# A change to a kernel

A Trainium2 kernel in raw Bass. Each change is traced through the code before it is run; then its result is given, and at the end why.

## The inputs

From the reference program:

~~~python
D_MODEL = 1024
BATCH = 1
SEQ = 512
DEPTH = 2
GRID_W = 64
CTX_LEN = 256
CONV_W = 512
CONV_K = 31
CONV_GROUPS = 8
RWKV_W = D_MODEL - CONV_W
HEAD = 64
N_HEADS = RWKV_W // HEAD
DECAY_RANK = 64
ICLR_RANK = 64
GATE_RANK = 160
SHIFT_K = 3
CONV_IN = 2 * CONV_W
RWKV_IN = 3 * RWKV_W + DECAY_RANK + ICLR_RANK + GATE_RANK
IN_COLS = CONV_IN + RWKV_IN
D_FF = -(-8 * D_MODEL // (3 * 256)) * 256
RMS_EPS = 1e-6
LN_EPS = 1e-5
GN_EPS = 64e-5
DECAY_SCALE = 0.606531
DEPTH_2 = 1
HEAD_DIM = 64
GQA_HEADS = 8
GQA_KV_HEADS = 2
GQA_GROUP = GQA_HEADS // GQA_KV_HEADS
DIFF_HEADS = 4
DIFF_V_DIM = 2 * HEAD_DIM
MIX_WIDTH = GQA_HEADS * HEAD_DIM + DIFF_HEADS * DIFF_V_DIM
A_Q_COLS = GQA_HEADS * HEAD_DIM
A_KV_COLS = GQA_KV_HEADS * HEAD_DIM
B_QK_COLS = DIFF_HEADS * 2 * HEAD_DIM
B_V_COLS = DIFF_HEADS * DIFF_V_DIM
QKV_COLS = A_Q_COLS + 2 * A_KV_COLS + 2 * B_QK_COLS + B_V_COLS
Q_BLOCK = 128
ROPE_THETA = 10000.0
N_EXPERTS = 32
TOP_K = 4
D_FF_2 = D_MODEL
SWIGLU_LIMIT = 7.0
def setup_inputs(seed=0):
    out = dict(first_inputs(seed))
    for name, value in second_inputs(seed + 1).items():
        if name != "x":
            out[name + "_2"] = value
    return out
def setup_inputs(seed=0):
    import zlib
    import numpy as np
    out = dict(_drawn_inputs(seed))
    spreads = {}
    factors = {'norm1_g': 3.325,
     'norm2_g': 4.054,
     'conv_b': 4.714,
     'cnorm_g': 6.199,
     'cnorm_b': 6.209,
     'decay_up': 3.767,
     'gn_g': 7.01,
     'gn_b': 6.611,
     'g_attn_2': 4.298,
     'gqa_q_norm_2': 8.0,
     'gqa_k_norm_2': 8.0,
     'diff_lambda_2': 2.799,
     'diff_subln_2': 3.944,
     'b_router_2': 17.981,
     'b_in_2': 8.0,
     'b_out_2': 25.687,
     'g_ffn_2': 2.785}
    for name, (base, spread) in spreads.items():
        noise = np.random.default_rng([zlib.crc32(name.encode()), seed]).standard_normal(out[name].shape)
        drawn = base * np.exp(spread * noise) if base else spread * noise
        out[name] = __import__('jax').numpy.asarray(drawn.astype(out[name].dtype))
    for name, factor in factors.items():
        out[name] = (out[name] * factor).astype(out[name].dtype)
    return out
~~~

## The kernel

This version passes the check below. Parts that the changes do not touch are left out, as marked.

~~~python
import numpy as np
from contextlib import ExitStack, contextmanager
import concourse.bass as bass
from concourse import mybir
F32 = mybir.dt.float32
U32, I32, F32R = mybir.dt.uint32, mybir.dt.int32, mybir.dt.float32r
ALU = mybir.AluOpType
ACT = mybir.ActivationFunctionType
AX_X = mybir.AxisListType.X
P = 128
DM = 1024
KT = DM // P
SEQ, CTX = 512, 256
GRID_W, GRID_R = 64, 8
GAP = 15
XO = CTX + GAP
W = XO + SEQ
TAPS = 31
PADW = GAP + W + GAP
FT = 22
RING = 4
SLOT = 2048
C = 64
# ... lines 24 to 26 left out
KEYS = CTX + SEQ
TK, TQ = KEYS // P, SEQ // P
NE, TOPK, CAP = 32, 4, P
ROUNDS = SEQ // CAP
EXPERT_SLOTS = 12
EXPERT_RING, HIGHS = 6, 5
OUT_SPLIT = 2
DOWN_SPLIT = 16
SPLIT_SLOTS = KT + OUT_SPLIT
# ... lines 36 to 41 stand in the diff
LAYER_VECS = [("ada_b", 48), ("norm1", 8), ("norm2", 8), ("k_k", 4), ("k_a", 4), ("r_k", 4), ("gn_g", 4),
# ... lines 43 to 78 left out
def input_steps(layer):
    n, turn = 0, None
    for slot in range(12):
# ... lines 82 to 90 left out
            yield "mod", mod_groups(layer)[i // 4], i % 4
        if i % 4 == 3:
            turn = mod_groups(layer)[i // 4]
    yield "turn", turn, None
EARLY_TAPS = 40
# ... lines 96 to 101 stand in the diff
    def value(self, sem, n):
        return n if self.turn is None else self.turn * self.per[sem] + n
    def next(self, sem, more=1):
        self.seen[sem] = self.seen.get(sem, 0) + more
        return self.value(sem, self.seen[sem])
# ... lines 107 to 109 left out
    def loop(self, eng, loops, per):
# ... lines 111 to 124 left out
        for sem in set(self.seen) | set(per):
            n = self.seen.get(sem, 0) - start.get(sem, 0)
            assert n == per.get(sem, 0), (sem, n, per.get(sem, 0))
            self.seen[sem] = start.get(sem, 0) + n * turns
class Results:
# ... lines 130 to 132 left out
    def pair(self, owner):
        self.n[owner] += 1
        self.tile += 1
        return (self.tile - 1) % 4
    def place(self, owner):
        j = self.pair(owner)
        stands = self.last.get(j, (None, 0))
        self.last[j] = (owner, self.n[owner])
        return (j,) + stands
NCHUNK = CS + XS
NL = len(LEVELS)
# ... lines 144 to 156 left out
def build(nc, ins, out):
    ctx = ExitStack()
    with ctx:
        def sb(name, cols, parts=P):
# ... lines 161 to 167 left out
        xt, xt_high = (t.rearrange("p (k w) -> p k w", k=KT) for t in sb_split("xt", KT * W))
        ht, ht_low = (t.rearrange("p (k w) -> p k w", k=KT) for t in sb_split("ht", KT * W))
        ring, ring_low = (t.rearrange("p (s c) -> p s c", s=RING) for t in sb_split("ring", RING * SLOT))
        vec = sb("vec", NV)
        con = sb("con", NC)
        mod = [sb(f"mod{b}", 96).rearrange("p (q k c) -> p q k c", q=6, k=KT) for b in range(2)]
        gain = [sb(f"gain{b}", 32).rearrange("p (h k c) -> p h k c", h=2, k=KT) for b in range(2)]
        rs = sb("rs", W)
        mark, junk = sb("mark", 1), sb("junk", 1)
        ahead, ahead_parts = sb_split("ahead", 4 * 512)
        work, work_parts = sb_split("work", 12 * W + 4 * W + 4 * W + 4 * PADW + 4 * W + 4450)
# ... lines 179 to 196 left out
        ht_high = work_parts[:, (FT + 4) * 768:(FT + 4) * 768 + KT * W].rearrange("p (k w) -> p k w", k=KT)
        w_high = ahead_parts.rearrange("p (h k c) -> p h k c", h=2, k=KT)
# ... lines 199 to 205 left out
        at = [0]
        def carve(n):
            at[0] += n
            assert at[0] <= work.shape[1], at[0]
            return work[:, at[0] - n:at[0]]
        con2 = carve(NC2)
        q_buf = carve(8 * SEQ).rearrange("p (k c) -> p k c", k=8)
# ... lines 213 to 225 stand in the diff
        y_bias_parts = work_parts[:, at[0] - TQ * DM:at[0]]
        glu, lin, sig, act = carve(DM), carve(DM), carve(DM), carve(DM)
        b_raw = work[0:2 * NE, at[0] - 4 * DM:at[0] - 2 * DM]
# ... lines 229 to 249 left out
        expv, rank_j, place = (carve(TQ * TOPK).rearrange("p (t j) -> p t j", t=TQ) for _ in range(3))
# ... lines 251 to 258 left out
        psum = ctx.enter_context(nc.psum_tensor("psum", [P, 8 * 512], F32))[:, :].rearrange("p (b c) -> p b c", b=8)
# ... lines 260 to 262 left out
        def Cn(name, rows=P):
            o, c = COFF[name]
            return con[0:rows, o:o + c]
        def C2(name):
            o, c = C2OFF[name]
            return con2[:, o:o + c]
# ... lines 269 to 274 left out
        slot_loaded = [sem(f"slot_loaded{i}") for i in range(RING)]
        slot_used = sem("slot_used")
        ready = {o: sem(f"product_ready_{o}") for o in ("dve", "act")}
        freed = {o: sem(f"product_read_{o}") for o in ("dve", "act")}
        dve_chain = sem("dve_chain")
        cond_ready = sem("cond_ready")
        cond_spread = sem("cond_spread")
# ... lines 282 to 287 left out
        h_ready = sem("h_ready")
# ... lines 289 to 316 left out
        restored = sem("restored")
# ... lines 318 to 321 left out
        con2_in = sem("con2_in")
        ctx2_in = sem("ctx2_in")
        lam_exp = sem("lam_exp")
        lam_ready = sem("lam_ready")
        attention_free = sem("attention_free")
        qk_normed = sem("qk_normed")
        roped = sem("roped")
        maxed = sem("maxed")
        prob_ready = sem("prob_ready")
        head_sq = sem("head_sq")
# ... lines 332 to 371 left out
        in_w_high = sem("in_w_high")
        in_w_low = sem("in_w_low")
# ... lines 374 to 406 left out
        def cs(t):
            return t[..., 0:CTX]
        def in_ready(layer):
            n, at_product = {"act": 0, "dve": 0}, []
            for step, i, h in input_steps(layer):
# ... lines 412 to 415 left out
                else:
                    owner = "dve" if i in (2, 3, 6, 7) else "act"
                    n[owner] += 1
                    at_product.append((owner, n[owner]))
            return at_product
# ... lines 421 to 426 stand in the diff
            return (lambda t: t) if with_ctx else xs
# ... lines 428 to 433 left out
        def halves(j):
            return psum[:, 2 * j, :], psum[:, 2 * j + 1, 0:CTX]
        def pairs4(t):
            return t.rearrange("p (k c) -> p k c", k=4)
        GROUPS, GROUP_PROB, UNITS, n_map = [], [], [], 0
# ... lines 439 to 446 left out
        for head, qt, maps in GROUPS:
            GROUP_PROB.append(n_map % 6)
            n_map += len(maps)
        def attention_steps():
            for u in range(len(UNITS) + 3):
                if u < len(UNITS):
                    yield "scores", u
                if 3 <= u and GROUPS[UNITS[u - 3][0]][1] == TQ - 1:
                    yield "weigh", u - 3
                if 2 <= u < len(UNITS) + 2:
                    yield "turn_over", u - 2
        def heads(t):
            return t.rearrange("p (g k c) -> p g k c", g=2, k=4)
# ... lines 460 to 462 left out
        def unit(i, n=1):
# ... lines 464 to 543 left out
        def _(pool):
# ... lines 545 to 547 left out
            for rows in (htok_rows, sum_rows):
                pool.dma_start(rows[SEQ:SEQ + P, :], ins["blank"]).then_inc(blank_in, 16)
            for k in range(KT):
                pool.wait_ge(x_tile, KT + k + 1)
                pool.dma_start(xt_rows[:, W * k:W * k + W], xt[:, k, :]).then_inc(spilled, 16)
# ... lines 553 to 561 stand in the diff
            for t in range(TQ):
# ... lines 563 to 609 left out
        def _(pe):
            w = Counts()
            banks = Results()
            slot = [0]
            used_up = [0]
            row_filled = [0]
            def matmul(*args, **kwargs):
                mm = pe.matmul(*args, **kwargs)
                if used_up[0]:
                    mm.then_inc(slot_used, used_up[0])
                    used_up[0] = 0
                return mm
            def take_slot():
                n = slot[0]
                slot[0] += 1
                pe.wait_ge(slot_loaded[n % RING], 16 * (n // RING + 1))
                return ring[:, n % RING, :]
            def skip_slot():
                slot[0] += 1
            def product(owner, terms, with_ctx=True, rows=P, used=0, with_x=True):
                j, stands, n_stands = banks.place(owner)
                if stands:
                    pe.wait_ge(freed[stands], n_stands)
                px, pc = halves(j)
                n = len(terms)
                for i, (lhs, rhs) in enumerate(terms):
                    if with_x:
                        mm = matmul(px[0:rows], lhs, xs(rhs), start=(i == 0), stop=(i == n - 1))
                if with_ctx:
                    for i, (lhs, rhs) in enumerate(terms):
                        mm = matmul(pc[0:rows], lhs, cs(rhs), start=(i == 0), stop=(i == n - 1))
                mm.then_inc(ready[owner], 1)
                used_up[0] += used
            def mod_slot(wide):
                wt = take_slot().rearrange("p (k c) -> p k c", k=KT)
                j, stands, n_stands = banks.place("act")
                if stands:
                    pe.wait_ge(freed[stands], n_stands)
                for k in range(KT):
                    r = slice(32 * (k % 4), 32 * (k % 4) + 32)
                    mm = matmul(psum[r, 2 * j, 0:256], wide[:, k, :], wt[:, k, :], start=(k < 4), stop=(k >= 4))
                mm.then_inc(ready["act"], 1)
                used_up[0] += 1
                row_filled[0] = banks.n["act"]
            def mod_turn(q, rows):
                pe.wait_ge(freed["act"], row_filled[0])
                j, stands, n_stands = banks.place("act")
                if stands:
                    pe.wait_ge(freed[stands], n_stands)
                for k in range(KT):
                    mm = matmul(psum[:, 2 * j, 2 * k:2 * k + 2], rows[:, q % 2, 128 * k:128 * k + 128], Cn("quarters"), start=True, stop=True)
                mm.then_inc(ready["act"], 1)
# ... lines 662 to 1012 left out
            for layer in range(2):
# ... lines 1014 to 1023 left out
                mean_square(layer == 0, "mix")
# ... lines 1025 to 1075 stand in the diff
                for step, u in attention_steps():
                    unit = UNITS[u]
                    head, qt, maps = GROUPS[unit[0]]
                    if step == "scores":
                        shared = len(unit) == 2
# ... lines 1081 to 1083 left out
                        for kind, tile, key, r in maps:
                            j, stands, n_stands = banks.place("act")
# ... lines 1086 to 1093 left out
                        for half in range(2 if shared else 0):
                            for j, (kind, tile, key, r) in zip(places, maps):
# ... lines 1096 to 1099 left out
                                else:
# ... lines 1101 to 1110 stand in the diff
                            mm.then_inc(ready["act"], 1)
                            turned[n] = banks.n["act"]
                    else:
                        pe.wait_ge(freed["act"], turned[unit[-1]])
                        j, stands, n_stands = banks.place("act")
# ... lines 1116 to 1290 left out
        def _(dve):
# ... lines 1292 to 1306 left out
            def spread_conditions(blocks, wide):
                dve.memset(wide, 0.0).then_inc(dve_chain, 1)
                dve.wait_ge(dve_chain, w.next(dve_chain))
                for i, b in enumerate(blocks):
                    ins = dve.tensor_copy(wide[:, i, :, 0:2], condv[b])
                ins.then_inc(cond_spread, 1)
                dve.wait_ge(cond_spread, w.next(cond_spread))
# ... lines 1314 to 1319 left out
            def norm(which, layer, with_ctx, final=None, counted=False):
# ... lines 1321 to 1323 left out
                for k in range(KT):
                    if final:
                        stt(xs(xt[:, k, :]), xs(xt[:, k, :]), V(final, k), xs(rs), ALU.mult, ALU.mult).then_inc(x_tile, 1)
                        continue
# ... lines 1328 to 1339 stand in the diff
            def clear_pads():
                dve.memset(work[:, 0:16 * W].rearrange("p (k w) -> p k w", k=16)[:, :, CTX:XO], 0.0)
# ... lines 1342 to 1722 left out
            for layer in range(2):
# ... lines 1724 to 1749 left out
                dve.wait_ge(restored, 16 * (layer + 1))
                add_gated(2, layer, layer == 0, True, "mix")
# ... lines 1752 to 1790 stand in the diff
                    nums, first = numbers[n]
# ... lines 1792 to 1796 left out
                    if m == 1:
                        ts(a, a, row_inv[:, first:first + 1], None, ALU.mult).then_inc(prob_ready, 1)
                        dve.wait_ge(prob_ready, w.next(prob_ready))
                        return
                    ts(a, a, row_inv[:, first:first + 1], None, ALU.mult)
                    tt(row_inv[:, first + 1:first + 2], row_inv[:, first + 1:first + 2], lam[:, 4:5], ALU.mult).then_inc(dve_chain, 1)
                    dve.wait_ge(dve_chain, w.next(dve_chain))
                    stt(a, prob[:, (first + 1) % 6, :], row_inv[:, first + 1:first + 2], a, ALU.mult, ALU.add).then_inc(prob_ready, 1)
                    dve.wait_ge(prob_ready, w.next(prob_ready))
                for step, u in attention_steps():
                    if step != "scores":
                        for _ in UNITS[u] if step == "turn_over" else [0]:
                            banks.pair("act")
                        continue
# ... lines 1811 to 1930 left out
            def experts(r):
# ... lines 1932 to 1964 left out
# ... lines 1965 to 1978 stand in the diff
            norm(1, 2, False)
# ... lines 1980 to 2000 left out
        def _(act):
            w = Counts()
            banks = Results()
            fn = act.activation
            def mod_part(rows, q, i):
                j = banks.pair("act")
                act.wait_ge(ready["act"], banks.n["act"])
                fn(rows[:, q % 2, 256 * i:256 * i + 256], psum[:, 2 * j, 0:256], ACT.Copy).then_inc(freed["act"], 1)
            def mod_turn(block_n, q):
                j = banks.pair("act")
                act.wait_ge(ready["act"], banks.n["act"])
                fn(mod[block_n % 2][:, q].rearrange("p k c -> p (k c)"), psum[:, 2 * j, 0:16], ACT.Copy).then_inc(freed["act"], 1)
            def squares(place, with_ctx, loaded=False, meanwhile=None):
# ... lines 2014 to 2026 left out
            def deviation(with_ctx):
                fn(junk, junk, ACT.Ln, bias=EPS, scale=0.0)
                j = banks.pair("act")
                act.wait_ge(ready["act"], banks.n["act"])
                for f, b in parts(with_ctx):
                    ins = fn(f(rs), halves(j)[b], ACT.Ln, bias=EPS)
                ins.then_inc(freed["act"], 1)
                act.wait_ge(freed["act"], banks.n["act"])
                for f, b in parts(with_ctx):
                    ins = fn(f(rs), f(rs), ACT.Exp, scale=-0.5)
                ins.then_inc(std_ready, 1)
            def shifted_tiles(shift, layer, with_ctx, modulations=0):
                if modulations:
# ... lines 2040 to 2046 stand in the diff
                        ins = fn(f(dst[:, k, :]), f(ht[:, k, :]), ACT.Identity, bias=mod[layer % 2][:, shift, k, b:b + 1])
                    ins.then_inc(h_ready, 1)
            def norm(shift, layer, with_ctx, place=None, final=False, modulations=0, meanwhile=None):
                if place:
                    squares(place, with_ctx, meanwhile=meanwhile)
                deviation(with_ctx)
                if not final:
                    shifted_tiles(shift, layer, with_ctx, modulations)
# ... lines 2055 to 2291 left out
            for layer in range(2):
# ... lines 2293 to 2312 left out
                for _ in range(8):
# ... lines 2314 to 2367 stand in the diff
                    head, qt, maps = GROUPS[UNITS[u][0]]
                    if step == "scores":
                        for _ in range(2):
                            m = n_map[0]
# ... lines 2372 to 2375 left out
                            src = psum[:, 2 * j:2 * j + 2, :].rearrange("p b c -> p (b c)")[:, 0:KEYS]
                            fn(prob[:, m % 6, :], src, ACT.Exp, bias=neg_max[:, m:m + 1], scale=0.125, accum_out=row_sum[:, m:m + 1]
                               ).then_inc(freed["act"], 1)
                    elif step == "turn_over":
                        for n in UNITS[u]:
# ... lines 2381 to 2387 stand in the diff
                        if head < 8:
                            fn(xs(ht[:, head // 2, :]), psum[:, 2 * j, :], ACT.Copy).then_inc(freed["act"], 1)
                        else:
                            fn(xs(ht[:, 4 + head - 8, :]), psum[:, 2 * j, :], ACT.Copy)
                            fn(q_buf[:, head - 8, :], psum[:, 2 * j, :], ACT.Square).then_inc(head_sq, 1)
# ... lines 2393 to 2452 left out
            def experts(r):
# ... lines 2454 to 2473 left out
                for j in range(OUT_SPLIT):
# ... lines 2475 to 2483 stand in the diff
                banks.pair("dve")
            norm(3, 2, False, "attn")
# ... lines 2486 to 2522 left out
def lay_out(inp):
# ... lines 2524 to 2533 left out
        for n, src in (("k_k", "k_k"), ("k_a", "k_a"), ("r_k", "r_k"), ("gn_g", "gn_g"), ("gn_b", "gn_b"),
                       ("conv_b", "conv_b"), ("cn_g", "cnorm_g"), ("cn_b", "cnorm_b")):
# ... lines 2536 to 2554 left out
    def slots(wt):
        k, n = wt.shape
        kt = k // P
        out = []
        for c in range(0, n, 256):
            for k0 in range(0, kt, 8):
                s = np.zeros((P, 8, 256), np.float32)
                part = wt[k0 * P:min(k0 + 8, kt) * P, c:c + 256]
                s[:, :part.shape[0] // P, :part.shape[1]] = part.reshape(-1, P, part.shape[1]).transpose(1, 0, 2)
                out.append(s.reshape(P, SLOT))
        return out
    ada = [slots(np.asarray(a)) for a in (inp["ada_w"][0], inp["ada_w"][1], inp["w_ada_2"][0])]
    stream = ada[0][0:8]
    for l in range(2):
# ... lines 2569 to 2585 left out
        for a, b in zip(g, u):
            stream += [a, b]
# ... lines 2588 to 2598 stand in the diff
    s[0:NE, 256:1280] = np.asarray(inp["b_out_2"][0])
    stream.append(s)
# ... lines 2601 to 2612 left out
    rot = np.zeros((P, P), np.float32)
# ... lines 2614 to 2643 left out
    vecs, stream = lay_out(inp)
# ... lines 2645 to 2648 left out
    ins = {n: nc.dram_tensor(n, a.shape, F32, kind="ExternalInput").ap() for n, a in arrays.items()}
# ... lines 2650 to 2653 left out
~~~

## The check

Each version is built for the chip and then run in the instruction-level simulator with its race detector on. The run must end, and the outputs must be finite and agree with the reference within bounds. A version can fail by a data race, a semaphore race, a deadlock, NaN or inf, wrong values, a read of memory that it has not written, or a refusal by the build. The simulator fills memory that was never written with NaN and refuses most reads of bytes that still belong to an earlier tile.

## Change 1, to the kernel above

~~~diff
--- before.py
+++ after.py
@@ -36,6 +36,8 @@
 FF_SLOT = (50, 126)
 IN_SLOT = (8, 84)
 MIX_SLOTS = 192
+QK_SLOT = 164
+V_K = ((0, 3), (3, 6), (6, 8))
 ALPHA, LIMIT = 1.702, 7.0
 EPS, LN_EPS, GN_EPS = 1e-6, 1e-5, 64e-5
 LAMBDA_INIT = 0.8 - 0.6 * float(np.exp(0.0))
@@ -96,6 +98,26 @@
 TAPS_AT = [0, 0, 5] + [7] * 13 + [3] * 4 + [4] * 3 + [0]
 assert sum(TAPS_AT) == 4 * TAPS - 4 and sum(TAPS_AT[:8]) == EARLY_TAPS
 CONV_ORDER = conv_order()
+def qk_with_ctx(u):
+    return u < 2 or u >= 10
+MEANS = {u: u - 4 for u in range(4, 10)}
+ROTS = {8: (6,), 9: (7,), 10: (8,), 11: (9, 0), 12: (1, 2), 13: (3, 4)}
+V_ROTS = {0: (5, 10), 1: (11,), 2: (12,), 3: (13,)}
+MOD_BESIDE = {2 * i: i for i in range(12)}
+TURN_BESIDE = {9: 3, 17: 4, 25: 5}
+def qkv_steps():
+    yield "unit", 0
+    yield "unit", 1
+    for u in range(2, 14):
+        yield "unit", u
+        if u in MEANS:
+            yield "mean", MEANS[u]
+        for t in ROTS.get(u, ()):
+            yield "rot", t
+    for t in range(TK):
+        yield "value", t
+        for r in V_ROTS.get(t, ()):
+            yield "rot", r
 class Counts:
     def __init__(self):
         self.seen, self.turn, self.per = {}, None, {}
@@ -213,13 +235,19 @@
         k_buf = carve(6 * KEYS).rearrange("p (k c) -> p k c", k=6)
         v_buf = carve(TK * 640).rearrange("p (t c) -> p t c", t=TK)
         pt_buf = carve(2 * TK * SEQ).rearrange("p (b t q) -> p b t q", b=2, t=TK)
-        sq_buf = work[:, at[0] - 2 * TK * SEQ:at[0] - 2 * TK * SEQ + 6 * KEYS].rearrange("p (k c) -> p k c", k=6)
+        h2_high = work_parts[:, at[0] - 2 * TK * SEQ:at[0] - 2 * TK * SEQ + KT * W].rearrange("p (k w) -> p k w", k=KT)
+        carve(KT * W - 2 * TK * SEQ)
         prob = carve(6 * KEYS).rearrange("p (b c) -> p b c", b=6)
+        sq_buf = prob
+        v_high = [work_parts[:, at[0] - 6 * KEYS:at[0] - 6 * KEYS + 1920], work_parts[:, at[0] - 6 * KEYS + 1920:at[0] - 6 * KEYS + 3840],
+                  ahead_parts[:, 0:1280]]
         neg_max, row_sum, row_inv = carve(64), carve(64), carve(64)
         lam = sb("lam", 8)
         rope_tmp = carve(SEQ)
-        row_2, cond_wide_2 = prob.rearrange("p b c -> p (b c)")[:, 0:2048].rearrange("p (b c) -> p b c", b=2), prob.rearrange(
-            "p b c -> p (b c)")[:, 2048:2048 + KT * 32].rearrange("p (b k c) -> p b k c", b=1, k=KT)
+        row_2 = prob.rearrange("p b c -> p (b c)")[:, 0:2048].rearrange("p (b c) -> p b c", b=2)
+        row_3 = ahead.rearrange("p (b c) -> p b c", b=2)
+        cond_wide_2 = work[:, 26112:26112 + KT * 32].rearrange("p (b k c) -> p b k c", b=1, k=KT)
+        assert at[0] <= 26112
         at[0] = NC2
         htok = carve(TQ * DM).rearrange("p (t c) -> p t c", t=TQ)
         y_bias = carve(TQ * DM).rearrange("p (t c) -> p t c", t=TQ)
@@ -421,6 +449,12 @@
         def in_weights(layer, u):
             slot, h = IN_SLOT[layer] + 3 * in_slot(u), in_half(u if u < 17 else u + 1)
             return slot, [t[:, slot % RING, :].rearrange("p (k c) -> p k c", k=KT)[:, :, 128 * h:128 * h + 128] for t in (ring, ring_low)]
+        def qk_weights(u):
+            slot, h = QK_SLOT + u // 2, u % 2
+            return slot, [t[:, slot % RING, :].rearrange("p (k c) -> p k c", k=KT)[:, :, 128 * h:128 * h + 128] for t in (ring, ring_low)]
+        def v_weights(i):
+            slot, n = QK_SLOT + 7 + i, 640 * (V_K[i][1] - V_K[i][0])
+            return slot, [t[:, slot % RING, 0:n] for t in (ring, ring_low)]
         def spills(layer):
             return 16 * KT * layer
         def whole(with_ctx):
@@ -553,9 +587,10 @@
             pool.wait_ge(rec_done, 2)
             pool.wait_ge(spilled, spills(1))
             pool.dma_start(spare, xt_rows).then_inc(restored, 16)
+            pool.wait_ge(restored, 32)
+            pool.dma_start(cs(xt), ins["ctx2_cm"]).then_inc(ctx2_in, 16)
             pool.wait_ge(attention_free, 1)
             pool.dma_start(con2, ins["con2"]).then_inc(con2_in, 16)
-            pool.dma_start(cs(xt), ins["ctx2_cm"]).then_inc(ctx2_in, 16)
             pool.wait_ge(blank_in, 16 * 3)
             pool.wait_ge(htok_ready, 1)
             pool.dma_start(b_raw, ins["b_in"]).then_inc(b_raw_in, 16)
@@ -1025,51 +1060,84 @@
                 feed_forward(layer == 0)
             else:
                 mean_square(False, "down")
-            def mods_after(slot):
-                if slot % 2 == 0 and 2 <= slot:
-                    mod_turn(slot // 2 + 1, row_2)
-                if slot < 8:
-                    for _ in range(2):
-                        mod_slot(cond_wide_2[:, 0])
+                pe.wait_ge(cond_spread, w.next(cond_spread))
+                for i in range(4):
+                    mod_slot(cond_wide_2[:, 0])
+                mod_turn(2, row_2)
+            def mod_beside(i, j, n):
+                wt = take_slot().rearrange("p (k c) -> p k c", k=KT)
+                for k in range(KT):
+                    r = slice(32 * (k % 4), 32 * (k % 4) + 32)
+                    matmul(psum[r, 2 * j + 1, 256:512], cond_wide_2[:, 0, k, :], wt[:, k, :], start=(k < 4), stop=(k >= 4))
+                used_up[0] += 1
+                row_filled[0] = n
+            def turn_beside(q, j):
+                pe.wait_ge(freed["act"], row_filled[0])
+                for k in range(KT):
+                    matmul(psum[:, 2 * j + 1, 256 + 2 * k:258 + 2 * k], row_3[:, q % 2, 128 * k:128 * k + 128], Cn("quarters"), start=True, stop=True)
+            def head_mean(t):
+                pe.wait_ge(head_sq, w.next(head_sq))
+                j, stands, n_stands = banks.place("act")
+                if stands:
+                    pe.wait_ge(freed[stands], n_stands)
+                mm = pe.matmul(psum[:, 2 * j, :], Cn("head_mean"), sq_buf[:, t, CTX:KEYS], start=True, stop=True)
+                if t < 2:
+                    mm = pe.matmul(psum[:, 2 * j + 1, 0:CTX], Cn("head_mean"), sq_buf[:, t, 0:CTX], start=True, stop=True)
+                mm.then_inc(ready["act"], 1)
+            def rotate(t, evicted):
+                if t < 6:
+                    pe.wait_ge(qk_normed, w.next(qk_normed))
+                else:
+                    pe.wait_ge(freed["act"], evicted)
+                j, stands, n_stands = banks.place("dve")
+                if stands:
+                    pe.wait_ge(freed[stands], n_stands)
+                src = k_buf[:, t, CTX:KEYS] if t < 2 else q_buf[:, t - 2, :] if t < 10 else k_buf[:, t - 8, CTX:KEYS]
+                pe.matmul(psum[:, 2 * j, :], C2("rot"), src, start=True, stop=True).then_inc(ready["dve"], 1)
+            def value_tile(t):
+                j, stands, n_stands = banks.place("act")
+                if stands:
+                    pe.wait_ge(freed[stands], n_stands)
+                c = P * t if t < 2 else XO + P * (t - 2)
+                for i, (k0, k1) in enumerate(V_K):
+                    if t == 0:
+                        take_slot()
+                        pe.wait_ge(in_w_low, w.next(in_w_low))
+                    for k in range(k0, k1):
+                        high, low = h2_high[:, k, c:c + P], ht_low[:, k, c:c + P]
+                        w_hi, w_lo = v_high[i], v_weights(i)[1][1]
+                        for n, (lhs, rhs) in enumerate(((high, w_hi), (high, w_lo), (low, w_hi))):
+                            for b in range(2):
+                                a = 640 * (k - k0) + 320 * b
+                                mm = matmul(psum[:, 2 * j + b, 0:320], lhs, rhs[:, a:a + 320], start=(k == 0 and n == 0),
+                                            stop=(k == KT - 1 and n == 2))
+                mm.then_inc(ready["act"], 1)
+                used_up[0] += 3 * int(t == TK - 1)
             def qkv():
-                pe.wait_ge(cond_spread, w.next(cond_spread))
-                for n, cols in enumerate((256, 256, 128)):
-                    wt = take_slot().rearrange("p (k c) -> p k c", k=KT)
-                    for t in range(TK):
-                        j, stands, n_stands = banks.place("act")
-                        if stands:
-                            pe.wait_ge(freed[stands], n_stands)
-                        c = P * t if t < 2 else XO + P * (t - 2)
+                evicted = {}
+                for step, u in qkv_steps():
+                    if step == "mean":
+                        head_mean(u)
+                    elif step == "rot":
+                        if u == 6:
+                            pe.wait_ge(con2_in, 16)
+                        rotate(u, evicted.get(u))
+                    elif step == "value":
+                        value_tile(u)
+                    elif u == 0:
+                        take_slot()
+                    elif u == 1:
+                        split_pair([(w_high[:, h], qk_weights(h)[1][1]) for h in range(2)], h2_high, ht_low, True, in_w_low)
+                    else:
+                        if u % 2 == 0:
+                            take_slot()
+                        pe.wait_ge(in_w_low, w.next(in_w_low))
+                        w_hi, w_lo = w_high[:, u % 2], qk_weights(u)[1][1]
+                        terms = []
                         for k in range(KT):
-                            if n == 0 and t == 0:
-                                pe.wait_ge(h_ready, w.next(h_ready))
-                            mm = matmul(psum[:, 2 * j, 0:cols], ht[:, k, c:c + P], wt[:, k, 0:cols], start=(k == 0), stop=(k == KT - 1))
-                        mm.then_inc(ready["act"], 1)
-                    used_up[0] += 1
-                    mods_after(n)
-                for t in range(7):
-                    wt = take_slot().rearrange("p (k c) -> p k c", k=KT)
-                    for h in range(2):
-                        product("act", [(wt[:, k, 128 * h:128 * h + 128], ht[:, k, :]) for k in range(KT)],
-                                with_ctx=t in (0, 5, 6), used=h)
-                    mods_after(3 + t)
-                for t in range(6):
-                    pe.wait_ge(head_sq, w.next(head_sq))
-                    j, stands, n_stands = banks.place("act")
-                    if stands:
-                        pe.wait_ge(freed[stands], n_stands)
-                    mm = matmul(psum[:, 2 * j, :], Cn("head_mean"), sq_buf[:, t, CTX:KEYS], start=True, stop=True)
-                    if t < 2:
-                        mm = matmul(psum[:, 2 * j + 1, 0:CTX], Cn("head_mean"), sq_buf[:, t, 0:CTX], start=True, stop=True)
-                    mm.then_inc(ready["act"], 1)
-                for t in range(14):
-                    if t < 6:
-                        pe.wait_ge(qk_normed, w.next(qk_normed))
-                    j, stands, n_stands = banks.place("dve")
-                    if stands:
-                        pe.wait_ge(freed[stands], n_stands)
-                    src = k_buf[:, t, CTX:KEYS] if t < 2 else q_buf[:, t - 2, :] if t < 10 else k_buf[:, t - 8, CTX:KEYS]
-                    matmul(psum[:, 2 * j, :], C2("rot"), src, start=True, stop=True).then_inc(ready["dve"], 1)
+                            terms += [(w_hi[:, k, :], h2_high[:, k, :]), (w_lo[:, k, :], h2_high[:, k, :]), (w_hi[:, k, :], ht_low[:, k, :])]
+                        product("act", terms, with_ctx=qk_with_ctx(u), used=u % 2)
+                        evicted[u] = banks.n["act"]
             def attention():
                 pe.wait_ge(roped, w.next(roped, 14))
                 turned = {}
@@ -1101,10 +1169,14 @@
                                     matmul(psum[:, 2 * j, :], q, k_buf[r, key, 0:512], start=True, stop=True)
                     elif step == "turn_over":
                         for n in unit:
-                            pe.wait_ge(prob_ready, w.next(prob_ready))
                             j, stands, n_stands = banks.place("act")
                             if stands:
                                 pe.wait_ge(freed[stands], n_stands)
+                            if n in MOD_BESIDE:
+                                mod_beside(MOD_BESIDE[n], j, banks.n["act"])
+                            if n in TURN_BESIDE:
+                                turn_beside(TURN_BESIDE[n], j)
+                            pe.wait_ge(prob_ready, w.next(prob_ready))
                             for t in range(TK):
                                 b, c = divmod(P * t, 512)
                                 mm = pe.transpose(psum[:, 2 * j + b, c:c + P], prob[:, GROUP_PROB[n], P * t:P * t + P], ident)
@@ -1328,12 +1400,13 @@
                     for f, b in parts(with_ctx):
                         ins = stt(f(ht[:, k, :]), f(xt[:, k, :]), gain[layer % 2][:, which, k, b:b + 1], f(rs), ALU.mult, ALU.mult)
                     ins.then_inc(normed, 1)
-                if layer < 2 and not final:
+                if not final and (layer, which) != (2, 1):
+                    high = h2_high if layer == 2 else ht_high if which else xt_high
                     for k in range(KT):
                         dve.wait_ge(h_ready, w.next(h_ready))
                         for f, b in parts(with_ctx):
                             ins = stt(f(ht_low[:, k, :]), f(ht[:, k, :]), mod[layer % 2][:, 3 * which, k, b:b + 1],
-                                      f((ht_high if which else xt_high)[:, k, :]).bitcast(F32), ALU.add, ALU.subtract)
+                                      f(high[:, k, :]).bitcast(F32), ALU.add, ALU.subtract)
                         ins.then_inc(input_split, 1)
                 if final:
                     dve.wait_ge(x_tile, w.next(x_tile, KT))
@@ -1752,39 +1825,62 @@
                 feed_forward(layer, only_first=True)
                 norm(1, layer, layer == 0)
                 feed_forward(layer)
+                if layer:
+                    spread_conditions((1,), cond_wide_2)
                 down(layer)
             norm(0, 1, False, "final1")
-            def lambdas():
+            for _ in range(5):
+                banks.pair("act")
+            def lambda_sums():
                 v = C2("lam").rearrange("p (a b c) -> p a b c", a=2, b=2)
                 prod = rope_tmp[:, 0:2 * 64].rearrange("p (a c) -> p a c", a=2)
                 tt(prod, v[:, :, 0, :], v[:, :, 1, :], ALU.mult).then_inc(dve_chain, 1)
                 dve.wait_ge(dve_chain, w.next(dve_chain))
                 dve.tensor_reduce(lam[:, 0:2], prod, AX_X, ALU.add).then_inc(lam_ready, 1)
                 dve.wait_ge(lam_ready, w.next(lam_ready))
+            def lambdas():
                 dve.wait_ge(lam_exp, w.next(lam_exp))
                 stt(lam[:, 4:5], lam[:, 3:4], -LAMBDA_INIT, lam[:, 2:3], ALU.add, ALU.subtract).then_inc(dve_chain, 1)
                 dve.wait_ge(dve_chain, w.next(dve_chain))
                 ts(lam[:, 5:6], V("subln"), 1.0 - LAMBDA_INIT, None, ALU.mult).then_inc(dve_chain, 1)
                 dve.wait_ge(dve_chain, w.next(dve_chain))
-            def norm_and_rope():
-                for _ in range(3 * TK + 14 + 16 + 4):
-                    banks.pair("act")
-                for t in range(6):
-                    banks.pair("act")
+            def qk_low(u):
+                dve.wait_ge(in_w_high, w.next(in_w_high))
+                raw, low = qk_weights(u)[1]
+                tt(low, raw, w_high[:, u % 2].bitcast(F32), ALU.subtract).then_inc(in_w_low, 1)
+            def v_low(i):
+                dve.wait_ge(in_w_high, w.next(in_w_high))
+                raw, low = v_weights(i)[1]
+                tt(low, raw, v_high[i].bitcast(F32), ALU.subtract).then_inc(in_w_low, 1)
+            def head_norms():
                 for t in range(6):
                     dve.wait_ge(gstd, w.next(gstd))
                     dst, a = (k_buf[:, t, :], 0) if t < 2 else (q_buf[:, t - 2, :], CTX)
                     stt(dst, dst, V("k_norm" if t < 2 else "q_norm"), sq_buf[:, t, a:KEYS], ALU.mult, ALU.mult).then_inc(qk_normed, 1)
                 dve.wait_ge(qk_normed, w.next(qk_normed, 6))
-                for t in range(14):
-                    j = banks.pair("dve")
-                    dve.wait_ge(ready["dve"], banks.n["dve"])
-                    dst = k_buf[:, t, CTX:KEYS] if t < 2 else q_buf[:, t - 2, :] if t < 10 else k_buf[:, t - 8, CTX:KEYS]
-                    tt(rope_tmp, psum[:, 2 * j, :], C2("sin"), ALU.mult).then_inc(freed["dve"], 1)
-                    tt(dst, dst, C2("cos"), ALU.mult).then_inc(dve_chain, 1)
-                    dve.wait_ge(dve_chain, w.next(dve_chain))
-                    tt(dst, dst, rope_tmp, ALU.add).then_inc(roped, 1)
-                    dve.wait_ge(roped, w.next(roped))
+            def rope(t):
+                j = banks.pair("dve")
+                dve.wait_ge(ready["dve"], banks.n["dve"])
+                dst = k_buf[:, t, CTX:KEYS] if t < 2 else q_buf[:, t - 2, :] if t < 10 else k_buf[:, t - 8, CTX:KEYS]
+                tt(rope_tmp, psum[:, 2 * j, :], C2("sin"), ALU.mult).then_inc(freed["dve"], 1)
+                tt(dst, dst, C2("cos"), ALU.mult).then_inc(dve_chain, 1)
+                dve.wait_ge(dve_chain, w.next(dve_chain))
+                tt(dst, dst, rope_tmp, ALU.add).then_inc(roped, 1)
+                dve.wait_ge(roped, w.next(roped))
+            def projections():
+                for step, u in qkv_steps():
+                    if step == "rot":
+                        rope(u)
+                        continue
+                    banks.pair("act")
+                    if step == "mean" and u == 5:
+                        head_norms()
+                    if step == "unit":
+                        if u + 2 < 14:
+                            qk_low(u + 2)
+                        if u >= 11:
+                            v_low(u - 11)
+                lambdas()
             def attention():
                 numbers, n_map = [], 0
                 def finish(n):
@@ -1965,14 +2061,14 @@
                 expert_gate(r, NE - 1)
             dve.memset(mark, 0.0).then_inc(attention_free, 1)
             dve.wait_ge(attention_free, w.next(attention_free))
-            dve.wait_ge(con2_in, 16)
-            dve.wait_ge(ctx2_in, 16)
-            lambdas()
-            spread_conditions((1,), cond_wide_2)
             for k in range(1, KT):
                 add_square(k, "ht", True)
+            qk_low(0)
+            qk_low(1)
             norm(0, 2, True)
-            norm_and_rope()
+            dve.wait_ge(con2_in, 16)
+            lambda_sums()
+            projections()
             attention()
             modulation(2, 2, 6)
             add_gated(2, 2, False, False, "attn")
@@ -2040,7 +2136,7 @@
                     act.wait_ge(modulated, w.next(modulated, modulations))
                 if layer == 1 and shift == 0:
                     act.wait_ge(spilled, spills(layer))
-                dst = ht if layer == 2 else ht_high if shift else xt_high
+                dst = (ht if shift else h2_high) if layer == 2 else ht_high if shift else xt_high
                 for k in range(KT):
                     act.wait_ge(normed, w.next(normed))
                     for f, b in parts(with_ctx):
@@ -2314,54 +2410,62 @@
                     banks.pair("dve")
             else:
                 norm(0, 1, False, "down", final=True, meanwhile=next_down(1))
-            def mods_after(slot):
-                if slot % 2 == 0 and 2 <= slot:
-                    mod_turn(2, slot // 2 + 1)
-                if slot < 8:
-                    for i in range(2 * slot, 2 * slot + 2):
-                        mod_part(row_2, 2 + i // 4, i % 4)
-            def projections():
-                for s, cols in enumerate((256, 256, 128)):
-                    for t in range(TK):
-                        j = banks.pair("act")
-                        act.wait_ge(ready["act"], banks.n["act"])
-                        c = (128, 384, 0)[s]
-                        fn(v_buf[:, t, c:c + cols], psum[:, 2 * j, 0:cols], ACT.Copy).then_inc(freed["act"], 1)
-                    mods_after(s)
-                for t in range(14):
-                    j = banks.pair("act")
-                    act.wait_ge(ready["act"], banks.n["act"])
-                    px, pc = halves(j)
-                    keys = t < 2 or t >= 10
-                    dst = k_buf[:, t if t < 2 else t - 8, CTX:KEYS] if keys else q_buf[:, t - 2, :]
-                    fn(dst, px, ACT.Copy)
-                    if keys:
-                        ins = fn(k_buf[:, t if t < 2 else t - 8, 0:CTX], pc, ACT.Copy)
-                    if t < 6:
-                        fn(sq_buf[:, t, CTX:KEYS], px, ACT.Square)
-                        if t < 2:
-                            fn(sq_buf[:, t, 0:CTX], pc, ACT.Square)
-                    fn(junk, junk, ACT.Copy).then_inc(freed["act"], 1)
-                    act.wait_ge(freed["act"], banks.n["act"])
-                    if t < 6:
-                        fn(junk, junk, ACT.Copy).then_inc(head_sq, 1)
-                        act.wait_ge(head_sq, w.next(head_sq))
-                    if t % 2:
-                        mods_after(3 + t // 2)
-                for t in range(6):
-                    j = banks.pair("act")
-                    act.wait_ge(ready["act"], banks.n["act"])
-                    px, pc = halves(j)
-                    ins = fn(sq_buf[:, t, CTX:KEYS], px, ACT.Ln, bias=EPS)
-                    if t < 2:
-                        ins = fn(sq_buf[:, t, 0:CTX], pc, ACT.Ln, bias=EPS)
-                    ins.then_inc(freed["act"], 1)
+                for i in range(4):
+                    mod_part(row_2, 2, i)
+                mod_turn(2, 2)
+            def qk_high(u):
+                slot, (raw, low) = qk_weights(u)
+                act.wait_ge(slot_loaded[slot % RING], 16 * (slot // RING + 1))
+                fn(w_high[:, u % 2], raw, ACT.Copy).then_inc(in_w_high, 1)
+            def v_parts(i):
+                slot, (raw, low) = v_weights(i)
+                act.wait_ge(slot_loaded[slot % RING], 16 * (slot // RING + 1))
+                if i == 0:
+                    act.wait_ge(qk_normed, 6)
+                fn(v_high[i], raw, ACT.Copy).then_inc(in_w_high, 1)
+            def head_deviations():
                 act.wait_ge(freed["act"], banks.n["act"])
                 for t in range(6):
                     r = sq_buf[:, t, 0 if t < 2 else CTX:KEYS]
                     fn(r, r, ACT.Exp, scale=-0.5).then_inc(gstd, 1)
-                for t in range(14):
-                    banks.pair("dve")
+                act.wait_ge(lam_ready, w.next(lam_ready))
+                fn(lam[:, 2:4], lam[:, 0:2], ACT.Exp).then_inc(lam_exp, 1)
+            def projections():
+                for step, t in qkv_steps():
+                    if step == "rot":
+                        banks.pair("dve")
+                        continue
+                    j = banks.pair("act")
+                    act.wait_ge(ready["act"], banks.n["act"])
+                    px, pc = halves(j)
+                    if step == "value":
+                        fn(v_buf[:, t, :].rearrange("p (b c) -> p b c", b=2), psum[:, 2 * j:2 * j + 2, 0:320], ACT.Copy).then_inc(freed["act"], 1)
+                    elif step == "mean":
+                        ins = fn(sq_buf[:, t, CTX:KEYS], px, ACT.Ln, bias=EPS)
+                        if t < 2:
+                            ins = fn(sq_buf[:, t, 0:CTX], pc, ACT.Ln, bias=EPS)
+                        ins.then_inc(freed["act"], 1)
+                        if t == 5:
+                            head_deviations()
+                    else:
+                        keys = qk_with_ctx(t)
+                        dst = k_buf[:, t if t < 2 else t - 8, CTX:KEYS] if keys else q_buf[:, t - 2, :]
+                        fn(dst, px, ACT.Copy)
+                        if keys:
+                            fn(k_buf[:, t if t < 2 else t - 8, 0:CTX], pc, ACT.Copy)
+                        if t < 6:
+                            fn(sq_buf[:, t, CTX:KEYS], px, ACT.Square)
+                            if t < 2:
+                                fn(sq_buf[:, t, 0:CTX], pc, ACT.Square)
+                        fn(junk, junk, ACT.Copy).then_inc(freed["act"], 1)
+                        act.wait_ge(freed["act"], banks.n["act"])
+                        if t < 6:
+                            fn(junk, junk, ACT.Copy).then_inc(head_sq, 1)
+                            act.wait_ge(head_sq, w.next(head_sq))
+                        if t + 2 < 14:
+                            qk_high(t + 2)
+                        if t >= 11:
+                            v_parts(t - 11)
             def attention():
                 n_map = [0]
                 for step, u in attention_steps():
@@ -2381,7 +2485,13 @@
                             j = banks.pair("act")
                             act.wait_ge(ready["act"], banks.n["act"])
                             src = psum[:, 2 * j:2 * j + 2, :].rearrange("p b c -> p (b c)")[:, 0:KEYS].rearrange("p (t q) -> p t q", q=P)
-                            fn(pt_buf[:, GROUPS[n][0] % 2, :, P * qt:P * qt + P], src, ACT.Copy).then_inc(freed["act"], 1)
+                            ins = fn(pt_buf[:, GROUPS[n][0] % 2, :, P * qt:P * qt + P], src, ACT.Copy)
+                            if n in MOD_BESIDE:
+                                i = MOD_BESIDE[n]
+                                ins = fn(row_3[:, (i // 4 + 3) % 2, 256 * (i % 4):256 * (i % 4) + 256], psum[:, 2 * j + 1, 256:512], ACT.Copy)
+                            if n in TURN_BESIDE:
+                                ins = fn(mod[0][:, TURN_BESIDE[n]].rearrange("p k c -> p (k c)"), psum[:, 2 * j + 1, 256:272], ACT.Copy)
+                            ins.then_inc(freed["act"], 1)
                     else:
                         j = banks.pair("act")
                         act.wait_ge(ready["act"], banks.n["act"])
@@ -2475,9 +2585,11 @@
                     split_high(r, NE, j)
                 gated_rows()
             act.wait_ge(ctx2_in, 16)
-            act.wait_ge(lam_ready, w.next(lam_ready))
-            fn(lam[:, 2:4], lam[:, 0:2], ACT.Exp).then_inc(lam_exp, 1)
-            norm(0, 2, True, "ht", modulations=2)
+            squares("ht", True)
+            qk_high(0)
+            qk_high(1)
+            deviation(True)
+            shifted_tiles(0, 2, True, modulations=2)
             projections()
             attention()
             for _ in range(8):
@@ -2588,11 +2700,15 @@
         stream += slots(np.asarray(inp["ffn_wd"][l]))
     wq = np.asarray(inp["w_qkv_2"][0])
     qa, ka, va, qb, kb, vb = (wq[:, a:b] for a, b in ((0, 512), (512, 640), (640, 768), (768, 1280), (1280, 1792), (1792, 2304)))
-    qkv = slots(vb) + slots(va)
-    qkv += slots(np.concatenate([ka[:, 0:64], ka[:, 0:64], ka[:, 64:128], ka[:, 64:128]], 1))
-    qkv += slots(qa) + slots(qb) + slots(kb)
-    for i, a in enumerate(qkv):
-        stream += [a] + ada[2][8 + 2 * i:10 + 2 * i]
+    stream += ada[2][8:12]
+    stream += slots(np.concatenate([ka[:, 0:64], ka[:, 0:64], ka[:, 64:128], ka[:, 64:128]], 1))
+    stream += slots(qa) + slots(qb) + slots(kb)
+    wv = np.concatenate([va, vb], 1).reshape(KT, P, 640).transpose(1, 0, 2)
+    for k0, k1 in V_K:
+        s = np.zeros((P, SLOT), np.float32)
+        s[:, 0:640 * (k1 - k0)] = wv[:, k0:k1].reshape(P, -1)
+        stream.append(s)
+    stream += ada[2][12:24]
     stream += slots(np.asarray(inp["w_o_2"][0]))
     s = np.zeros((P, SLOT), np.float32)
     s[:, 0:256] = np.asarray(inp["w_router_2"][0]).reshape(KT, P, NE).transpose(1, 0, 2).reshape(P, -1)
~~~

### Trace

**Step 1. Hunks in order.**
- Constants: `QK_SLOT`, `V_K`.
- New schedule: `qkv_steps`, `MEANS`, `ROTS`, `V_ROTS`, `MOD_BESIDE`, `TURN_BESIDE`.
- Work layout: `h2_high` over `pt_buf` plus a 120-column pad, `sq_buf = prob`, `v_high`, `row_3` in `ahead`, `cond_wide_2` at 26112.
- Helpers `qk_weights` and `v_weights`.
- Pool: the `cs(xt)` load moves ahead of `attention_free`.
- PE: four modulation slots end layer 1; split products, means, rotations and values are interleaved; modulation runs beside transposes.
- DVE: the norm split now covers layer 2; conditions are spread in layer 1; `qk_low`, `v_low`, `rope`, `lambdas` are reordered.
- ACT: the mirror of all this. `lay_out`: new stream order.

**Step 2. Does the stream match the slot numbers?** `FF_SLOT` 126 plus 22 gate/up slots plus 12 down slots gives 160. `ada[2][8:12]` takes 160 to 163, key and query weights 164 to 170 (1+2+2+2), V 171 to 173, `ada[2][12:24]` 174 to 185. `QK_SLOT = 164` and `QK_SLOT + 7 + i` = 171 agree. The old block was 10+16 = 26 slots and the new one is 4+7+3+12 = 26, so `MIX_SLOTS` need not move. PE takes 4, then 164 at unit 0, 165 to 170 at even units, three at value 0, then twelve in `mod_beside`.

**Step 3. Can the ring stall?** `v_parts(2)` at unit 13 wants slot 173, ring place 1, last held by 169 (units 10, 11). Unit 11 sets `used=1`, and the first `matmul` of unit 12 carries the increment. Slot 172 replaces 168 (units 8, 9), released by unit 10. Means and rotations use `pe.matmul` and only delay a release to the next unit. Slot 170 is released at value 0. The three V slots are released by the first scores matmul, with 174 free to load earlier. No cycle.

**Step 4. Weight halves.** ACT order of `in_w_high`: units 0, 1, then u+2 after each unit, and V parts 0, 1, 2 after units 11, 12, 13. DVE: `qk_low(0)`, `qk_low(1)`, then `qk_low(u + 2)` and `v_low(u - 11)`; the same order, 17 in all. PE takes twelve for units 2 to 13 and three for V, leaving two for `split_pair`, whose body is left out. `qk_high(13)` overwrites `w_high[1]` after `ready` of unit 11, its last reader. `v_high[2]` covers `w_high[0]` and 256 columns of `w_high[1]`, and is written only after unit 13's product.

**Step 5. `sq_buf` under `v_high`.** `v_high[0]` covers columns 0 to 1919 of `prob`, hence squares of tiles 0 to 2. Might the write overtake DVE's reads? `act.wait_ge(qk_normed, 6)` in `v_parts(0)` follows all six `stt`; `v_parts(1)` follows it on ACT. DVE reaches `head_norms` at mean 5, before unit 11, so this wait cannot lock. `row_2`, also in `prob`, is last read by `mod_turn(2, row_2)`, before the unit products whose `ready` precedes ACT's first Square.

**Step 6. Bank order.** Around unit 9, PE places u8, m4, r6, u9, m5, r7. m5 reuses u8's pair and waits its `freed["act"]`; r7 reuses m4's. DVE and ACT walk the same `qkv_steps`, calling `pair` for the other owner. The five earlier pairs (four slots, one turn) match DVE's `range(5)`. Rotations below 6 come as 0,1,2,3,4,5 and count `qk_normed` 1 to 6. Others wait for `evicted[t]`, set at unit t: rot 6 follows unit 8, rot 10 follows value 0. Fourteen rotations meet `roped` 14.

**Step 7. Value product.** `h2_high` tile c is 0,128 then 271 onward; `rhs` is 320 columns at `640 * (k - k0) + 320 * b`, at most 1920, inside the slot. Each bank's start is k=0, n=0 and its stop k=7, n=2, so each bank holds one group of 24. The Trainium skill's PSUM page allows one bank per matmul; 320 fp32 fits. Column order va then vb equals the old destinations 0 and 128. The copy reads two banks into `[P,2,320]`, equal shapes.

**Step 8. Modulation beside transposes.** For n=0, `mod_beside(0)` writes columns 256:512 of bank 2j+1; transposes 4 and 5 write columns 0:256. Would their start flag harm the sums? By the skill's PSUM page a first matmul clears bits, not data, and the eight accumulations end before the transposes start. ACT copies both before one `freed`. Slots i=0..3 (n=0,2,4,6) fill row 1 and turn q=3 at n=9 reads row `3 % 2` = 1; i=4..7 fill row 0, turned at n=17; i=8..11 start at n=16 after the n=9 turn, turned at n=25. `row_filled` is the group count whose `freed` follows the copy. `row_3` overlies `v_high[2]`, whose last reader is value 5, earlier on PE.

**Step 9. Space.** `work` has 24·783+3252+4450 = 26494 columns; `cond_wide_2` ends at 26368. With `NC2` taken as cos, sin, rot and lam, about 1408, the attention layout ends near 25528, under the 26112 assert.

**Step 10. Does `cond_wide_2` hit live data?** `ht_high` spans 19968 to 26232, so 26112 to 26231 is the tail of its tile 7, still read by layer 1's feed-forward. DVE memsets it after its own `feed_forward(layer)`. If that ends on the last up product's `ready`, PE has finished reading, because the skill's TensorE page says matmuls complete in order. The body is left out. `row_2` lies there too, but ACT writes it after a `mod_slot` product that follows mean-square on PE.

**Step 11. Moved context load.** DVE lost `dve.wait_ge(ctx2_in, 16)`. Its first read of `cs(xt)` is in `norm(0, 2, True)`, after ACT, which waited `ctx2_in`, issued squares and `std_ready`. The DMA waits `restored` 32; layer 1 afterwards works with `with_ctx` false, on `xs` only. `add_square` touches `ht`.

**Step 12. Lambda and `h_ready`.** `con2_in` precedes `lambda_sums`; ACT waits `lam_ready` in `head_deviations`, and DVE waits `lam_exp` at the end of `projections`, so no circle. `head_norms` needs only the six Exps before it. DVE's `norm` now takes eight more `h_ready`, and PE no longer takes them in `qkv` itself. Whether `split_pair` and later waits count to suit is in left-out lines.

**Step 13. Weighing.** No printed line yields a fault. The riskiest new access is the memset of `cond_wide_2` over `ht_high`'s tail, closed only by the unseen end of DVE's `feed_forward`. Among printed accesses it is `v_high[0]` over `sq_buf`, closed by `act.wait_ge(qk_normed, 6)`. The forecast is a pass; should it fail, a race at 26112 is the likeliest form.

Verdict before the run: it passes the check (chance of passing: 73 in 100).

### Result

The version passed the check. It also gave the right result on a Trainium2 chip.

## Why change 1 passed

A near version failed with a data race:

~~~text
PsumBankConflict: PSUM bank conflict (core 0): DVE READ(psum) and the earlier PE WRITE(psum) both use PSUM bank 1, partitions 0-31, and nothing orders them: the earlier instruction is PE instruction #19359 and engine DVE is only synchronized with PE instructions through #19354.
Prior Instruction I-23002 :  PE Matmult out=[dt.float32@psum_set+768:[[4096, 32], [1, 256]]] in=[dt.float32@ring_set+5120:[[8192, 128], [1, 256]], dt.float32@work_set+26240:[[26494, 128], [1, 32]]] start_tensor_calc=False stop_tensor_calc=True tile_size=(128, 32) tile_position=(0, 0) 
[cut]
~~~

From that version to this one (the hunks that bear on the fault; 7 others are left out):

~~~diff
--- before.py
+++ after.py
@@ -457,6 +456,4 @@
             slot, n = QK_SLOT + 7 + i, 640 * (V_K[i][1] - V_K[i][0])
             return slot, [t[:, slot % RING, 0:n] for t in (ring, ring_low)]
-        def side(i):
-            return psum[:, 2 * (i % 4) + 1, 256:512]
         def spills(layer):
             return 16 * KT * layer
@@ -491,8 +488,4 @@
                 if 3 <= u and GROUPS[UNITS[u - 3][0]][1] == TQ - 1:
                     yield "weigh", u - 3
-                if u in (5, 9, 13):
-                    yield "turn", u // 4 + 2
-                if 1 <= u <= 12:
-                    yield "mod", u - 1
                 if 2 <= u < len(UNITS) + 2:
                     yield "turn_over", u - 2
@@ -1073,24 +1065,15 @@
                     mod_slot(cond_wide_2[:, 0])
                 mod_turn(2, row_2)
-            def mod_aside(i):
+            def mod_beside(i, j, n):
                 wt = take_slot().rearrange("p (k c) -> p k c", k=KT)
-                n = banks.aside("act")
-                pe.wait_ge(freed["act"], aside_read[aside[0] % 4])
                 for k in range(KT):
                     r = slice(32 * (k % 4), 32 * (k % 4) + 32)
-                    mm = matmul(side(aside[0])[r], cond_wide_2[:, 0, k, :], wt[:, k, :], start=(k < 4), stop=(k >= 4))
-                mm.then_inc(ready["act"], 1)
+                    matmul(psum[r, 2 * j + 1, 256:512], cond_wide_2[:, 0, k, :], wt[:, k, :], start=(k < 4), stop=(k >= 4))
                 used_up[0] += 1
-                aside_read[aside[0] % 4] = row_filled[0] = n
-                aside[0] += 1
-            def turn_aside(q):
+                row_filled[0] = n
+            def turn_beside(q, j):
                 pe.wait_ge(freed["act"], row_filled[0])
-                n = banks.aside("act")
-                pe.wait_ge(freed["act"], aside_read[aside[0] % 4])
                 for k in range(KT):
-                    mm = matmul(side(aside[0])[:, 2 * k:2 * k + 2], row_3[:, q % 2, 128 * k:128 * k + 128], Cn("quarters"), start=True, stop=True)
-                mm.then_inc(ready["act"], 1)
-                aside_read[aside[0] % 4] = n
-                aside[0] += 1
+                    matmul(psum[:, 2 * j + 1, 256 + 2 * k:258 + 2 * k], row_3[:, q % 2, 128 * k:128 * k + 128], Cn("quarters"), start=True, stop=True)
             def head_mean(t):
                 pe.wait_ge(head_sq, w.next(head_sq))
@@ -1194,8 +1170,12 @@
                     elif step == "turn_over":
                         for n in unit:
-                            pe.wait_ge(prob_ready, w.next(prob_ready))
                             j, stands, n_stands = banks.place("act")
                             if stands:
                                 pe.wait_ge(freed[stands], n_stands)
+                            if n in MOD_BESIDE:
+                                mod_beside(MOD_BESIDE[n], j, banks.n["act"])
+                            if n in TURN_BESIDE:
+                                turn_beside(TURN_BESIDE[n], j)
+                            pe.wait_ge(prob_ready, w.next(prob_ready))
                             for t in range(TK):
                                 b, c = divmod(P * t, 512)
@@ -2524,5 +2486,11 @@
                             act.wait_ge(ready["act"], banks.n["act"])
                             src = psum[:, 2 * j:2 * j + 2, :].rearrange("p b c -> p (b c)")[:, 0:KEYS].rearrange("p (t q) -> p t q", q=P)
-                            fn(pt_buf[:, GROUPS[n][0] % 2, :, P * qt:P * qt + P], src, ACT.Copy).then_inc(freed["act"], 1)
+                            ins = fn(pt_buf[:, GROUPS[n][0] % 2, :, P * qt:P * qt + P], src, ACT.Copy)
+                            if n in MOD_BESIDE:
+                                i = MOD_BESIDE[n]
+                                ins = fn(row_3[:, (i // 4 + 3) % 2, 256 * (i % 4):256 * (i % 4) + 256], psum[:, 2 * j + 1, 256:512], ACT.Copy)
+                            if n in TURN_BESIDE:
+                                ins = fn(mod[0][:, TURN_BESIDE[n]].rearrange("p k c -> p (k c)"), psum[:, 2 * j + 1, 256:272], ACT.Copy)
+                            ins.then_inc(freed["act"], 1)
                     else:
                         j = banks.pair("act")
~~~

The easiest place to break is the modulation matmuls put into the free upper half, columns 256:512, of a bank that attention also uses. The deciding rule is the skill's PSUM page: two engines collide per bank and quadrant, even in disjoint columns. In this version `mod_beside` writes bank `2 * j + 1` of the turn-over's own pair, after `banks.place("act")` and `pe.wait_ge(freed[stands], n_stands)`. The transposes' `ready` covers those writes on PE's in-order queue. ACT alone reads the pair, both copies before one `freed`; DVE only counts it with `banks.pair("act")`.

The near version lacked that wait. `side(i)` chose a bank by its own counter, and, apart from its slot's load, `mod_aside` waited only for `aside_read`, ACT's last read of that side. The message's output offset 768 is bank 1, column 256; `ring_set+5120` is ring place 2, k=4, and `work_set+26240` is also k=4. Bank 1 together with place 2 gives slot 174, i=0, issued at u=1. A DVE read of bank 1, likely the row maximum over scores, was ordered after PE only through #19354, and write #19359 had no order with it. The score-pair reader on DVE is in left-out lines, so the pair is likely, not named.

The trace in hindsight. The forecast was right. Step 8 came nearest: its modulation rows, turns and group order recount correctly (i=0..3 to row 1, i=4..7 to row 0, i=8..11 to row 1). But about the shared bank it asked only about start flags and ACT's copies, and never about DVE in the same bank or the `freed[stands]` wait that closes it; step 13 ranked column 26112 above it.

The sums 160, 26494, 26232 and 24 hold; with 1408 taken for `NC2`, so does 25528. Steps 10 and 12 rested on left-out bodies, step 4 on `split_pair`, step 9 on the guess for `NC2`. The pass settles the simulator doubts about 26112 and the `h_ready` counts; the chip run showed right values.

To carry over. When matmuls are moved into unused columns of a PSUM bank that other work uses, check that they wait for every engine's last access to that bank and quadrant, DVE included, and not only for the last reader of their own columns.
